# A change to a kernel

A Trainium2 kernel in raw Bass. Each change is traced through the code before it is run; then its result is given, and at the end why.

## The inputs

From the reference program:

~~~python
D_MODEL = 1024
BATCH = 1
SEQ = 512
DEPTH = 2
CHUNK = 64
N_META = 16
N_A_LAYERS = DEPTH // 2
N_B_LAYERS = DEPTH - N_A_LAYERS
S5_GROUP = 16
S5_GROUPS = D_MODEL // S5_GROUP
S5_STATE = 64
S5_MIN_STEP = 1e-3
S5_MAX_STEP = 1e-1
N_HEADS = 16
N_KV_HEADS = 4
HEAD_DIM = 64
GQ = N_HEADS // N_KV_HEADS
WINDOW = 128
WINDOW_CHUNKS = WINDOW // CHUNK
FFN_DIM = 2816
CONV_WIDTH = 3
RMS_EPS = 1e-6
NEG_INF = -1e30
kernel_name = 'yoco_s5_swa_sink_convffn_meta'
_drawn_inputs = setup_inputs
def setup_inputs(seed: int = 0) -> dict:
    key = jax.random.key(seed)
    ks = jax.random.split(key, 24)
    nrm = jax.random.normal
    f32 = jnp.float32
    D, F, G, P, Hc = D_MODEL, FFN_DIM, S5_GROUPS, S5_STATE, S5_GROUP
    qd, kvd = N_HEADS * HEAD_DIM, 2 * N_KV_HEADS * HEAD_DIM
    n_idx = jnp.arange(P, dtype=f32)
    return {
        'x': nrm(ks[0], (BATCH, SEQ, D), f32),
        'meta': nrm(ks[1], (N_META, D), f32),
        's5_norm': 1.0 + 0.02 * nrm(ks[2], (N_A_LAYERS, D), f32),
        's5_lambda_re': -0.5 + 0.01 * nrm(ks[3], (N_A_LAYERS, G, P), f32),
        's5_lambda_im': math.pi * n_idx + 0.01 * nrm(ks[4], (N_A_LAYERS, G, P), f32),
        's5_log_step': jax.random.uniform(ks[5], (N_A_LAYERS, G), f32, math.log(S5_MIN_STEP), math.log(S5_MAX_STEP)),
        's5_b_re': nrm(ks[6], (N_A_LAYERS, G, P, Hc), f32) * (2 * Hc) ** -0.5,
        's5_b_im': nrm(ks[7], (N_A_LAYERS, G, P, Hc), f32) * (2 * Hc) ** -0.5,
        's5_c_re': nrm(ks[8], (N_A_LAYERS, G, Hc, P), f32) * (2 * P) ** -0.5,
        's5_c_im': nrm(ks[9], (N_A_LAYERS, G, Hc, P), f32) * (2 * P) ** -0.5,
        's5_d': nrm(ks[10], (N_A_LAYERS, D), f32),
        's5_w_glu': nrm(ks[11], (N_A_LAYERS, D, 2 * D), f32) * D ** -0.5,
        'kv_norm': 1.0 + 0.02 * nrm(ks[12], (D,), f32),
        'w_kv': nrm(ks[13], (D, kvd), f32) * D ** -0.5,
        'attn_norm': 1.0 + 0.02 * nrm(ks[14], (N_B_LAYERS, D), f32),
        'w_q': nrm(ks[15], (N_B_LAYERS, D, qd), f32) * D ** -0.5,
        'sinks': 0.5 * nrm(ks[16], (N_B_LAYERS, N_HEADS), f32),
        'w_o': nrm(ks[17], (N_B_LAYERS, qd, D), f32) * qd ** -0.5,
        'ffn_norm': 1.0 + 0.02 * nrm(ks[18], (DEPTH, D), f32),
        'ffn_w_up': nrm(ks[19], (DEPTH, D, 2 * F), f32) * D ** -0.5,
        'ffn_conv': nrm(ks[20], (DEPTH, CONV_WIDTH, 2 * F), f32) * CONV_WIDTH ** -0.5,
        'ffn_w_down': nrm(ks[21], (DEPTH, F, D), f32) * F ** -0.5,
        'final_norm': 1.0 + 0.02 * nrm(ks[22], (D,), f32),
    }
def setup_inputs(seed=0):
    import zlib
    import numpy as np
    out = dict(_drawn_inputs(seed))
    spreads = {}
    factors = {'s5_norm': 5.671,
     's5_lambda_re': 8.0,
     's5_b_re': 2.898,
     's5_b_im': 2.92,
     's5_c_re': 2.888,
     's5_c_im': 2.876,
     'kv_norm': 8.0,
     'attn_norm': 8.0,
     'sinks': 4.288,
     'ffn_norm': 2.784,
     'final_norm': 2.825}
    for name, (base, spread) in spreads.items():
        noise = np.random.default_rng([zlib.crc32(name.encode()), seed]).standard_normal(out[name].shape)
        drawn = base * np.exp(spread * noise) if base else spread * noise
        out[name] = __import__('jax').numpy.asarray(drawn.astype(out[name].dtype))
    for name, factor in factors.items():
        out[name] = (out[name] * factor).astype(out[name].dtype)
    return out
~~~

## The kernel

This version passes the check below. Parts that the changes do not touch are left out, as marked.

~~~python
from contextlib import ExitStack
import numpy as np
import concourse.bass as bass
from concourse import mybir
F32 = mybir.dt.float32
F32R = mybir.dt.float32r
I32 = mybir.dt.int32
ACT = mybir.ActivationFunctionType
ALU = mybir.AluOpType
AX = mybir.AxisListType
P = 128
D = 1024
SEQ = 512
META = 16
L = SEQ + META
HALF = L // 2
KD = D // P
FFN = 2816
KF = FFN // P
EPS = 1e-6
G, S, HC = 64, 64, 16
# ... lines 22 to 27 stand in the diff
NQ = NCH + 1
BAND = 2 * CH
KEYS = BAND + META
HD = 64
HEADS = 16
# ... lines 33 to 48 left out
class Chain:
    def __init__(self, eng, sem):
        self.eng, self.sem, self.base, self.moving, self.k = eng, sem, 0, None, 0
    def did(self, ins):
        self.k += 1
        ins.then_inc(self.sem, 1)
        return self.value()
# ... lines 56 to 60 left out
    def sync(self):
        self.eng.wait_ge(self.sem, self.value())
    def link(self, ins):
        self.did(ins)
        self.sync()
# ... lines 66 to 71 left out
def trunk(nc, x, meta, s5_norm, s5_lambda_re, s5_lambda_im, s5_log_step, s5_b_re, s5_b_im, s5_c_re, s5_c_im,
# ... lines 73 to 78 left out
    def at(name, col, cols, dtype=F32):
        assert first + col + cols <= last, name
        return nc.alloc_sbuf_tensor_at(name, [P, cols], dtype, offset=4 * (first + col))
# ... lines 82 to 84 left out
        def put(self, name, cols, dtype=F32):
            assert self.col + cols <= self.end, (name, self.col + cols - self.end)
            t = at(name, self.col, cols, dtype)
            self.col += (cols + 7) // 8 * 8
            return t
    W_RAW, W_SPL = 2 * KS * P, 4 * KS * P
    Z_K = 0
    Z_H = Z_K + 616
    Z_RAW = Z_H + KD * L
    Z_SPL = Z_RAW + W_RAW
    Z_A = Z_SPL + W_SPL
    Z_B = Z_A + 2 * KD * L
    Z_C = Z_B + 2 * KF * L
    C_COLS = last - first - Z_C
    z = Zone(Z_K, Z_H - Z_K)
    ident = z.put("ident", P)
# ... lines 101 to 111 left out
    raw = at("raw", Z_RAW, W_RAW)[:].rearrange("p (b c) -> p b c", b=2)
    zs = Zone(Z_SPL, W_SPL)
    w_hi = zs.put("w_hi", W_SPL // 2, F32R)[:].rearrange("p (b c) -> p b c", b=2)
    w_lo = zs.put("w_lo", W_SPL // 2, F32R)[:].rearrange("p (b c) -> p b c", b=2)
    tiles = lambda t, n: t[:].rearrange("p (k n) -> p k n", k=n)
    za = Zone(Z_A, 2 * KD * L)
    xa_hi = tiles(za.put("xa_hi", KD * L, F32R), KD)
    xa_lo = tiles(za.put("xa_lo", KD * L, F32R), KD)
    zb = Zone(Z_B, 2 * KF * L)
    act_hi = tiles(zb.put("act_hi", KF * L, F32R), KF)
    act_lo = tiles(zb.put("act_lo", KF * L, F32R), KF)
    f32 = lambda ap: ap.bitcast(F32)
    def tile_of(t, m, a=0, b=L):
        return t[:, m, a:b] if isinstance(m, int) else t[:, bass.ds(m, 1), a:b].rearrange("p a n -> p (a n)")
    def column(t, m):
        return t[:, m:m + 1] if isinstance(m, int) else t[:, bass.ds(m, 1)]
# ... lines 128 to 134 stand in the diff
            for r in range(2)]
# ... lines 136 to 157 stand in the diff
    pi = zp.put("pm_int", P, I32)
    lst = zp.put("lst", 2)
    stp = zp.put("stp", 2)
    se = {n: zp.put("se_" + n, 2) for n in ("a", "b", "c", "d")}
    sei = zp.put("se_int", 2, I32)
    g5row = zp.put("g5row", TH)
# ... lines 164 to 167 left out
    win_t = zh.put("win_t", 2 * 2 * 4 * TH)[:].rearrange("p (b r q t h) -> p b r q t h", b=2, r=2, q=4, t=T)
    win = zh.put("win", 2 * 2 * 4 * P)[:].rearrange("p (b r q s) -> p b r q s", b=2, r=2, q=4)
    zr = Zone(Z_RAW, W_RAW)
    bbar = [zr.put(f"bbar{r}", PAIRS * HC)[:].rearrange("p (q h) -> p q h", q=PAIRS) for r in range(2)]
# ... lines 172 to 177 stand in the diff
    zs = Zone(Z_SPL, W_SPL)
    kern = zs.put("kern", 2 * 8 * TH)[:].rearrange("p (b q c) -> p b q c", b=2, q=8)
    zs = Zone(Z_SPL + 4 * TH * 7, W_SPL - 4 * TH * 7)
    bpad = [zs.put(f"bpad{r}", PAIRS * 2 * HC)[:].rearrange("p (q g h) -> p q g h", q=PAIRS, g=2) for r in range(2)]
    zc = Zone(Z_C, C_COLS)
    rinv = zc.put("rinv", L)
# ... lines 184 to 192 left out
    zc = Zone(Z_C + 3 * L + 2 * L, 2 * (L + 2) + 2 * L + L)
# ... lines 194 to 198 left out
    zb = Zone(Z_B, 2 * KF * L)
# ... lines 200 to 205 left out
    za = Zone(Z_A, 2 * KD * L)
# ... lines 207 to 213 left out
    za = Zone(Z_A, 2 * KD * L)
# ... lines 215 to 222 left out
    with ctx:
        sem = lambda name: ctx.enter_context(nc.semaphore(name))
# ... lines 225 to 227 left out
        raw_landed = [sem("raw_landed0"), sem("raw_landed1")]
        hi_done, lo_done, slab_used = sem("hi_done"), sem("lo_done"), sem("slab_used")
        act_chain, dve_chain, pool_chain = sem("act_chain"), sem("dve_chain"), sem("pool_chain")
        consts_set, x_in, par_in, rows_in, b_in, c_in, g5_in, d_in, xt_in = (
            sem(n) for n in ("consts_set", "x_in", "par_in", "rows_in", "b_in", "c_in", "g5_in", "d_in", "xt_in"))
        angles_ready, sincos_ready, par_ready, ssq5_ready, rst5_ready, xn_ready = (
            sem(n) for n in ("angles_ready", "sincos_ready", "par_ready", "ssq5_ready", "rst5_ready", "xn_ready"))
        s5_full = sem("s5_full")
# ... lines 236 to 242 stand in the diff
        glu_x_hi = sem("glu_x_hi")
        glu_sig, glu_mul, ubuf_zero = sem("glu_sig"), sem("glu_mul"), sem("ubuf_zero")
        RES = ("glu", "dn0", "o", "dn1")
        h_done, sq_done, acc_zero, acc_done, x_hi_done, x_lo_done = (
            {p: sem(f"{n}_{p}") for p in RES} for n in ("h_done", "sq_done", "acc_zero", "acc_done", "x_hi_done",
                                                        "x_lo_done"))
        stat_full, stat_read, rinv_ready = (
            {p: sem(f"{n}_{p}") for p in ("glu", "dn0", "o")} for n in ("stat_full", "stat_read", "rinv_ready"))
        UPS = ("up0", "up1")
        up_evicted, tap_done, conv_gate, silu_done, act_done, act_hi_done, act_lo_done = (
            {p: sem(f"{n}_{p}") for p in UPS} for n in ("up_evicted", "tap_done", "conv_gate", "silu_done", "act_done",
                                                        "act_hi_done", "act_lo_done"))
        dint_set, dist_abs, dist_set, pads_zero = (sem(n) for n in ("dint_set", "dist_abs", "dist_set", "pads_zero"))
        kv_evicted, v_full, v_copied, kv_written, k_in, v_in = (
            sem(n) for n in ("kv_evicted", "v_full", "v_copied", "kv_written", "k_in", "v_in"))
        xq_hi_done, xq_lo_done, q_evicted, scores_done, m_ready, exp_done, rden_ready, p_ready = (
            sem(n) for n in ("xq_hi_done", "xq_lo_done", "q_evicted", "scores_done", "m_ready", "exp_done",
                             "rden_ready", "p_ready"))
        pt_full, pt_copied, pv_done, ao_hi_done, ao_lo_done = (
            sem(n) for n in ("pt_full", "pt_copied", "pv_done", "ao_hi_done", "ao_lo_done"))
        hg_done, ot_full, ot_copied, fin_full, fin_rms, fin_rinv, scaled_act, scaled_dve, written = (
# ... lines 264 to 273 stand in the diff
        def full_wait(eng, name):
            eng.wait_ge(s5_full, fill_of[name] + 1)
        def copied_wait(eng, name):
            n = fill_of[name]
            eng.wait_ge(s5_free[n % 4], n // 4 + 1)
        def frees(ins, name):
            ins.then_inc(s5_free[fill_of[name] % 4], 1)
        @block.sync
        def _(sp):
            dma = sp.dma_start
            dma(pm["lr"][0:PAIRS, :], s5_lambda_re[0].rearrange("(q t) s -> q (t s)", t=2)).then_inc(par_in, 16)
            dma(pm["li"][0:PAIRS, :], s5_lambda_im[0].rearrange("(q t) s -> q (t s)", t=2)).then_inc(par_in, 16)
            dma(lst[0:PAIRS, :], s5_log_step[0].rearrange("(q t) -> q t", t=2)).then_inc(par_in, 16)
            dma(xc[0:2, :], meta.rearrange("(c t) d -> c (t d)", t=T)).then_inc(x_in, 16)
            dma(xc[2:NC, :], x[0].rearrange("(c t) d -> c (t d)", t=T)).then_inc(x_in, 16)
            for t in range(T):
                dma(g5row[0:G, t * HC:(t + 1) * HC], s5_norm[0].rearrange("(g h) -> g h", g=G)).then_inc(g5_in, 16)
            for n, g in enumerate((ffn_norm[0], kv_norm, attn_norm[0], ffn_norm[1], final_norm)):
                dma(grow[n * KD:(n + 1) * KD, :], g.rearrange("(k p) -> k p", p=P)).then_inc(rows_in, 16)
# ... lines 293 to 295 left out
            dma(sinkrow[:, :], sinks[0].partition_broadcast(P)).then_inc(rows_in, 16)
            for r, b in enumerate((s5_b_re, s5_b_im)):
                dma(braw[r], b[0].rearrange("(q t) s h -> (t s) q h", t=2)).then_inc(b_in, 16)
            for r, c in enumerate((s5_c_re, s5_c_im)):
                for t in range(2):
                    dma(craw[r][:, :, t, :],
                        c[0].rearrange("g h s -> (g h) s").rearrange("(r q) s -> q r s", r=KD)).then_inc(c_in, 16)
# ... lines 303 to 312 stand in the diff
                for t in range(T):
                    for g2 in range(2):
                        dma(toep[t * HC:(t + 1) * HC, 16 * b:16 * (b + 1), t * HC:TH].rearrange(
                                "p (q g) c -> p q g c", g=2)[:, :, g2],
                            kern[g2 * HC:(g2 + 1) * HC, b % 2, :, 0:TH - t * HC]).then_inc(toep_in[b], 16)
            def load(buf, src, nk, split):
                if split is not None:
# ... lines 320 to 327 stand in the diff
                with sp.Fori(start, turns) as i:
                    cols = [sp.snap(i * (2 * P) + c) for c in (0, other, P, other + P)]
                    split = [sp.snap(i * 4 + (base + n - 1)) for n in range(4)]
                    for n in range(4):
                        load(n % 2, w[:, :, bass.ds(cols[n], P)], KD, split[n])
            def down(w, base):
                with sp.Fori(0, KD) as i:
                    col = sp.snap(i * P)
# ... lines 336 to 408 left out
        def _(act):
            chain = Chain(act, act_chain)
            run = nc.scalar.activation
# ... lines 412 to 426 left out
            for t in range(T):
                if t >= 2:
                    chain.wait(chain.value() - 1)
# ... lines 430 to 432 left out
            run(ssq5[0:NC, :], ssq5[0:NC, :], ACT.Sqrt, scale=1.0 / D, bias=eps[0:NC, :]).then_inc(ssq5_ready, 1)
            act.wait_ge(rst5_ready, 1)
            for t in range(T):
                run(xn[0:NC, :, t, :], xc[0:NC, t * D:(t + 1) * D].rearrange("c (g h) -> c g h", g=G), ACT.Copy,
                    scale=rst5[0:NC, t:t + 1]).then_inc(xn_ready, 1)
            for r in range(2):
                name = f"c{r}"
                full_wait(act, name)
                for t in range(2):
                    part = slice(t * S, (t + 1) * S)
                    ins = run(cpow[r][part, :, 0, :].rearrange("p (b x) h -> p b x h", b=2),
# ... lines 444 to 474 stand in the diff
                    full_wait(act, f"t{k - 2}")
                for half in range(2):
                    ins = run(gy[0:NC, k % 2].rearrange("c t (b g h) -> c b g t h", b=2, h=HC)[:, half],
# ... lines 478 to 491 stand in the diff
                    act.wait_ge(acc_done[p], m - 1)
                run(sq[:, par, :], tile_of(h, m), ACT.Square).then_inc(sq_done[p], 1)
                if g is not None:
                    mi = m if isinstance(m, int) else act.snap(m)
                    run(tile_of(xa_hi, mi), tile_of(h, mi), ACT.Copy, scale=column(gain(g), mi)
                        ).then_inc(x_hi_done[p], 1)
            def rms(p):
                act.wait_ge(stat_full[p], 1)
                run(halves(rinv[:, :]), acc_of(3), ACT.Sqrt, scale=1.0 / D, bias=eps[:, :]).then_inc(stat_read[p], 1)
            def gate(m, par):
# ... lines 502 to 504 left out
                run(halves(sig[:, par, :]), acc_of(2 * par + 1), ACT.Sigmoid).then_inc(glu_sig, 1)
# ... lines 506 to 639 left out
            if runs("dn1"):
# ... lines 641 to 644 left out
                for n in (0, 2):
                    run(otok[:, n, :], otok[:, n, :], ACT.Copy, scale=rinv[:, n:n + 1]).then_inc(scaled_act, 1)
        @block.tensor
        def _(pe):
            mm, tr = nc.tensor.matmul, nc.tensor.transpose
            def begin(name):
                n = fill_of[name]
                if n >= 4:
                    pe.wait_ge(s5_free[n % 4], n // 4)
                return slot[n % 4]
            pe.wait_ge(consts_set, 1)
            pe.wait_ge(par_ready, 1)
            pe.wait_ge(g5_in, 16 * T)
            pe.wait_ge(rows_in, 16 * 7)
# ... lines 659 to 664 stand in the diff
                ins = tr(ps[:, 0, 232 + n * 4 * KF:232 + (n + 1) * 4 * KF], crow[0:4 * KF, n * P:(n + 1) * P],
                         ident[0:4 * KF, 0:4 * KF])
            ins.then_inc(s5_full, 1)
            pe.wait_ge(c_in, 64)
            for r in range(2):
                ps = begin(f"c{r}")
# ... lines 671 to 673 left out
                ins.then_inc(s5_full, 1)
            pe.wait_ge(xn_ready, T)
            for b in range(8):
                ps = begin(f"u{b}")
                for n in range(8):
                    ins = tr(ps[:, n // 4, (n % 4) * NC:(n % 4 + 1) * NC], xn[0:NC, 8 * b + n].rearrange("c t h -> c (t h)"),
# ... lines 680 to 685 stand in the diff
                    for q in range(4):
# ... lines 687 to 709 stand in the diff
                    q = 8 * b + n
                    for r in range(2):
# ... lines 712 to 725 stand in the diff
                ps = begin(f"y{k}")
                for n in range(8):
                    g, u = 8 * k + n, 2 * k + n // 4
                    if n % 4 == 0:
                        pe.wait_ge(zpad_ready, u + 1)
                    o = ps[0:NC, n // 4, (n % 4) * TH:(n % 4 + 1) * TH]
                    mm(o, u5[:, g, :], toep[:, g, :], start=True, stop=False)
                    for r in range(2):
                        ins = mm(o, zpad[:, u % 3, (n // 2) % 2, n % 2, r, :],
                                 cpow[r][:, g // 2, 1:T + 1, :].rearrange("p k h -> p (k h)"),
                                 start=False, stop=r == 1)
                    if n == 3:
                        ins.then_inc(zpad_used, 1)
                ins.then_inc(s5_full, 1)
            def operand(k):
                copied_wait(pe, f"y{k}")
                ps = begin(f"t{k}")
# ... lines 743 to 754 stand in the diff
                for k in range(nk):
                    if ready is not None:
                        ready(k)
                    for n, (w, xx) in enumerate(((w_hi, x_hi), (w_hi, x_lo), (w_lo, x_hi))):
                        for half, (a, b) in enumerate(((0, cut), (cut, L))):
                            ins = mm(slot[dst][:, half, 0:b - a], w[:, buf, k * P:(k + 1) * P], xx[:, k0 + k, a:b],
# ... lines 761 to 823 left out
            def attention():
# ... lines 825 to 852 left out
                def heads(j, hp, e, ahead):
# ... lines 854 to 868 left out
                    def product(t):
                        pe.wait_ge(pt_copied, hp * GRP + (t + 1))
                        for n in range(GRP):
                            blk = GRP * t + n
                            for half in range(2):
                                part = slice(half * HD, (half + 1) * HD)
# ... lines 875 to 950 left out
        def _(dve):
            chain = Chain(dve, dve_chain)
            tt, ts, stt = nc.vector.tensor_tensor, nc.vector.tensor_scalar, nc.vector.scalar_tensor_tensor
            copy = nc.vector.tensor_copy
# ... lines 955 to 972 left out
            def cmul(o, a, b, tmp):
                tt(o[0], a[0], b[0], ALU.mult)
                tt(tmp[0], a[1], b[1], ALU.mult)
                tt(o[1], a[0], b[1], ALU.mult)
                chain.did(tt(tmp[1], a[1], b[0], ALU.mult))
                chain.sync()
                tt(o[0], o[0], tmp[0], ALU.subtract)
                chain.did(tt(o[1], o[1], tmp[1], ALU.add))
                chain.sync()
# ... lines 982 to 1024 left out
            nc.vector.reciprocal(rst5[0:NC, :], ssq5[0:NC, :]).then_inc(rst5_ready, 1)
            full_wait(dve, "par")
            ps = fslot("par")
            for r in range(2):
                copy(lpow[r][:, 1, :], ps[:, 0, r * PAIRS:(r + 1) * PAIRS])
# ... lines 1030 to 1035 stand in the diff
                copy(sink[part, :], sinkrow[part, :].rearrange("p (a b) -> p a b", b=2)[:, :, half])
            last = copy(conv_w[:, :], ps[:, 0, 232:232 + 12 * KF])
# ... lines 1038 to 1055 stand in the diff
                    ins = copy(bpad[r][part, :, g2, :], bbar[r][part, :, :])
            ins.then_inc(bpad_ready, 1)
            def in_map(b):
                if b >= 2:
                    full_wait(dve, f"w{b - 2}")
# ... lines 1061 to 1067 stand in the diff
                tt(o[1], lp[0], bb[1], ALU.mult)
                link(tt(tmp[1], lp[1], bb[0], ALU.mult))
                tt(o[0], o[0], tmp[0], ALU.subtract)
                tt(o[1], o[1], tmp[1], ALU.add).then_inc(win_t_ready, 1)
                dve.wait_ge(win_t_ready, b + 1)
            dve.wait_ge(xn_ready, T)
            in_map(0)
            in_map(1)
            for b in range(8):
                full_wait(dve, f"u{b}")
                g8 = slice(8 * b, 8 * b + 8)
                frees(tt(u5[:, g8, :].rearrange("p (a g) c -> p a g c", a=2),
# ... lines 1080 to 1110 stand in the diff
                for half in range(2):
                    view = lambda t: t[:, k, :].rearrange("p (c b t) -> p b t c", b=2, t=T // 2)[:, half]
# ... lines 1113 to 1128 stand in the diff
                tt(hm, acc_of(e), hm, ALU.add).then_inc(h_done[p], 1)
                if g is not None:
                    dve.wait_ge(x_hi_done[p], m + 1)
                    stt(tile_of(xa_lo, m), tile_of(h, m), column(gain(g), m), f32(tile_of(xa_hi, m)),
                        ALU.mult, ALU.subtract).then_inc(x_lo_done[p], 1)
            def inverse_rms(p, scaled=False):
# ... lines 1135 to 1137 left out
                if scaled:
                    ts(rinv8[:, :], rinv[:, :], HD ** -0.5, None, ALU.mult).then_inc(rinv_ready[p], 1)
# ... lines 1140 to 1155 left out
            def up(p, l, before):
# ... lines 1157 to 1178 left out
                par = [0]
# ... lines 1180 to 1191 left out
            def attention():
# ... lines 1193 to 1203 left out
                def q_out(hp, e):
# ... lines 1205 to 1207 left out
                    for x in range(2):
                        part = slice(x * HD, (x + 1) * HD)
# ... lines 1210 to 1291 left out
        def _(pool):
            chain = Chain(pool, pool_chain)
            link = chain.link
            tt, ts, memset = nc.gpsimd.tensor_tensor, nc.gpsimd.tensor_scalar, nc.gpsimd.memset
# ... lines 1296 to 1301 left out
            pool.wait_ge(consts_set, 1)
            link(tt(diag2[0:2 * HC, :], ident[0:2 * HC, 0:HC], ident[0:2 * HC, HC:2 * HC], ALU.add))
            tt(dskip[0:2 * HC], drow[0:2 * HC], diag2[0:2 * HC, None, :].to_broadcast([2 * HC, PAIRS, HC]), ALU.mult
               ).then_inc(dskip_ready, 1)
# ... lines 1306 to 1318 stand in the diff
                link(tt(o[0], o[0], tmp, ALU.add))
# ... lines 1320 to 1335 stand in the diff
                   ).then_inc(lo_done, 1)
            def add_square(p, m, par):
                pool.wait_ge(sq_done[p], m + 1)
                if isinstance(m, int) and m == 0:
# ... lines 1340 to 1342 left out
                tt(acc[:, :], acc[:, :], sq[:, par, :], ALU.add).then_inc(acc_done[p], 1)
# ... lines 1344 to 1380 left out
            def down(p, base, nxt):
                def tile(m, e, last):
                    if is0(m):
                        pool.wait_ge(act_done[{"dn0": "up0", "dn1": "up1"}[p]], KF)
                        if p == "dn0":
                            pool.wait_ge(stat_full["glu"], 1)
                            d = dint[:, :].rearrange("p (n j) -> p n j", n=NQ)
                            for half in range(2):
                                part = slice(half * CH, (half + 1) * CH)
# ... lines 1390 to 1476 left out
~~~

## The check

Each version is built for the chip and then run in the instruction-level simulator with its race detector on. The run must end, and the outputs must be finite and agree with the reference within bounds. A version can fail by a data race, a semaphore race, a deadlock, NaN or inf, wrong values, a read of memory that it has not written, or a refusal by the build. The simulator fills memory that was never written with NaN and refuses most reads of bytes that still belong to an earlier tile. The race detector takes semaphore waits and drains, with what follows from them, as order. Queue order serves between TensorE's matmuls and transposes, except in the row-tile case below; on another engine it does not order a compute instruction's write after an earlier compute instruction's read, whatever the distance. It also counts as data races, when nothing orders them, two engines on one PSUM bank and 32-partition quadrant, reads included; two matmuls from different row tiles of one tiling mode into one bank and quadrant; and two Pool instructions in which different Q7 cores both read or both write the same 16 partitions, the cores being counted from each operand's start partition. A wait on an engine's compute instruction covers its earlier compute instructions. Most reads of SBUF or PSUM bytes last written under another tensor's name are refused, padding included.

## Change 1, to the kernel above

~~~diff
--- before.py
+++ after.py
@@ -22,6 +22,7 @@
 T = 8
 NC = L // T
 PAIRS = G // 2
+NV = NC - 1
 TH = T * HC
 CH = 64
 NCH = SEQ // CH
@@ -128,7 +129,6 @@
     za = Zone(Z_A, 2 * KD * L)
     xc = za.put("xc", T * D)
     za = Zone(Z_A, 2 * KD * L)
-    xt = za.put("xt", 5 * D)
     zb = Zone(Z_B, 2 * KF * L)
     u5 = zb.put("u5", G * NC)[:].rearrange("p (g c) -> p g c", g=G)
     cpow = [zb.put(f"cpow{r}", PAIRS * (T + 1) * HC)[:].rearrange("p (q k h) -> p q k h", q=PAIRS, k=T + 1)
@@ -136,22 +136,23 @@
     toep = zb.put("toep", G * TH)[:].rearrange("p (g c) -> p g c", g=G)
     xn = at("xn", Z_B + G * NC + 2 * PAIRS * (T + 1) * HC, G * TH)[:].rearrange(
         "p (g t h) -> p g t h", g=G, t=T)
-    dtmp = [zb.put(f"dtmp{n}", 512) for n in range(2)]
-    ptmp = zb.put("ptmp", 4 * (T + 1) * HC)
+    zpad = zb.put("zpad", 3 * 8 * NC)[:].rearrange("p (u q g r c) -> p u q g r c", u=3, q=2, g=2, r=2)
+    Z_ZPAD = zb.col - 3 * 8 * NC
+    ltmp = [at(f"ltmp{n}", Z_ZPAD + 512 * n, 512) for n in range(2)]
+    xt = at("xt", Z_B + G * NC + 2 * PAIRS * (T + 1) * HC, 4 * D)
+    xt_meta = at("xt_meta", Z_B + G * NC + PAIRS * (T + 1) * HC, D)
+    dtmp = [at(f"dtmp{n}", Z_A + 14 * L + 520 * n, 520) for n in range(2)]
     zc = Zone(Z_C, C_COLS)
-    zst = zc.put("zst", 2 * PAIRS * NC)[:].rearrange("p (q r c) -> p q r c", q=PAIRS, r=2)
+    phase = zc.put("phase", PAIRS * 2 * NV)[:].rearrange("p (q r c) -> p q r c", q=PAIRS, r=2)
+    zrot = zc.put("zrot", 2 * 8 * NV)[:].rearrange("p (b q r c) -> p b q r c", b=2, q=4, r=2)
     gy = zc.put("gy", 2 * T * P)[:].rearrange("p (b t c) -> p b t c", b=2, t=T)
     lpow = [zc.put(f"lpow{r}", PAIRS * (T + 1))[:].rearrange("p (k q) -> p k q", k=T + 1) for r in range(2)]
     coef = [zc.put(f"coef{r}", PAIRS) for r in range(2)]
-    l8a = zc.put("l8a", 2 * PAIRS)[:].rearrange("p (q r) -> p q r", r=2)
-    l8b = zc.put("l8b", 2 * PAIRS)[:].rearrange("p (q r) -> p q r", r=2)
-    st1 = zc.put("st1", 2 * PAIRS)[:].rearrange("p (q r) -> p q r", r=2)
-    st2 = zc.put("st2", 2 * PAIRS)[:].rearrange("p (q r) -> p q r", r=2)
+    rho = zc.put("rho", PAIRS)
+    ph = [zc.put(f"ph{n}", 2 * PAIRS)[:].rearrange("p (r q) -> p r q", r=2) for n in range(2)]
     gain5 = zc.put("gain5", G)
     ssq5 = zc.put("ssq5", T)
     rst5 = zc.put("rst5", T)
-    zpad = at("zpad", Z_B + G * NC + 2 * PAIRS * (T + 1) * HC + G * TH, 3 * 8 * NC)[:].rearrange(
-        "p (u q g r c) -> p u q g r c", u=3, q=2, g=2, r=2)
     zp = Zone(Z_C, 2 * PAIRS * NC)
     pm = {n: zp.put("pm_" + n, P) for n in ("lr", "li", "ar", "ai", "r", "th", "n", "s", "c", "a", "b", "d",
                                             "lbr", "lbi", "cr", "ci")}
@@ -172,6 +173,7 @@
     dskip = zr.put("dskip", PAIRS * HC)[:].rearrange("p (q h) -> p q h", q=PAIRS)
     drow = zr.put("drow", PAIRS * HC)[:].rearrange("p (q h) -> p q h", q=PAIRS)
     diag2 = zr.put("diag2", HC)
+    ptmp = zr.put("ptmp", 4 * T * HC)
     zs = Zone(Z_SPL, W_SPL)
     braw = [zs.put(f"braw{r}", PAIRS * HC)[:].rearrange("p (q h) -> p q h", q=PAIRS) for r in range(2)]
     craw = [zs.put(f"craw{r}", KD * 2 * S)[:].rearrange("p (r t s) -> p r t s", r=KD, t=2) for r in range(2)]
@@ -236,7 +238,7 @@
         s5_free = [sem(f"s5_free{n}") for n in range(4)]
         lpow_ready, cpow_ready, dskip_ready, toep_zero = (
             sem(n) for n in ("lpow_ready", "cpow_ready", "dskip_ready", "toep_zero"))
-        win_t_ready, scan_done, kern_d_ready = (sem(n) for n in ("win_t_ready", "scan_done", "kern_d_ready"))
+        win_t_ready, kern_d_ready = (sem(n) for n in ("win_t_ready", "kern_d_ready"))
         bpad_ready, zpad_zero, zpad_ready, zpad_used = (
             sem(n) for n in ("bpad_ready", "zpad_zero", "zpad_ready", "zpad_used"))
         toep_in = [sem(f"toep_in{b}") for b in range(4)]
@@ -264,10 +266,11 @@
             sem(n) for n in ("hg_done", "ot_full", "ot_copied", "fin_full", "fin_rms", "fin_rinv", "scaled_act",
                              "scaled_dve", "written"))
         block = ctx.enter_context(nc.Block())
-        fills = (["par", "c0", "c1"] + [f"u{b}" for b in range(8)]
-                 + [name for b in range(8) for name in (f"w{b}", f"v{b}")]
-                 + [f"g{b}" for b in range(4)] + [f"h{k}" for k in range(KD)]
-                 + ["y0"] + [name for k in range(1, KD) for name in (f"y{k}", f"t{k - 1}")] + [f"t{KD - 1}"])
+        fills = ["par", "c0", "c1"] + [f"u{b}" for b in range(8)]
+        for b in range(8):
+            fills += [f"w{b}", f"v{b}"] + [f"g{b // 2}"] * (b % 2 == 0)
+            fills += [f"y{b - 2}"] * (b >= 2) + [f"t{b - 3}"] * (b >= 3)
+        fills += ["y6", "t5", "y7", "t6", "h0", "h1", "h2", "h3", "t7", "h4", "h5", "h6", "h7"]
         fill_of = {name: n for n, name in enumerate(fills)}
         fslot = lambda name: slot[fill_of[name] % 4]
         N_FILLS = [len([n for n in range(len(fills)) if n % 4 == k]) for k in range(4)]
@@ -303,10 +306,6 @@
             for g2 in range(2):
                 dma(drow[g2 * HC:(g2 + 1) * HC], s5_d[0].rearrange("(q g h) -> g q h", g=2, h=HC)[g2].partition_broadcast(HC)
                     ).then_inc(d_in, 16)
-            full_wait(sp, "u7")
-            dma(xt[:, 0:4 * D].rearrange("p (n d) -> p n d", n=4), x[0].rearrange("(n p) d -> p n d", p=P)
-                ).then_inc(xt_in, 16)
-            dma(xt[0:META, 4 * D:5 * D], meta).then_inc(xt_in, 16)
             sp.wait_ge(toep_zero, 1)
             for b in range(4):
                 sp.wait_ge(kern_d_ready, b + 1)
@@ -320,8 +319,12 @@
                     sp.wait_ge(hi_done, split)
                     sp.wait_ge(lo_done, split)
                 dma(raw[:, buf, 0:nk * P].rearrange("p (k c) -> p k c", k=nk), src).then_inc(raw_landed[buf], 16)
+            sp.wait_ge(win_t_ready, 8)
             load(0, glu_v[:, :, 0:P], KD, None)
             load(1, glu_v[:, :, D:D + P], KD, None)
+            full_wait(sp, "y3")
+            dma(xt[:, :].rearrange("p (n d) -> p n d", n=4), x[0].rearrange("(n p) d -> p n d", p=P)).then_inc(xt_in, 16)
+            dma(xt_meta[0:META, :], meta).then_inc(xt_in, 16)
             load(0, glu_v[:, :, P:2 * P], KD, 1)
             load(1, glu_v[:, :, D + P:D + 2 * P], KD, 2)
             def two_streams(w, start, turns, other, base):
@@ -444,31 +447,18 @@
                               fslot(name)[part, :, :].rearrange("p b (x t h) -> p b x t h", t=2, h=HC)[:, :, :, t, :],
                               ACT.Copy, scale=(1.0, -1.0)[r])
                 frees(ins, name)
-            for b in range(8):
+            def input_map(b):
                 name = f"w{b}"
                 full_wait(act, name)
-                ins = run(win[:, b % 2].rearrange("p r q s -> p r (q s)"), fslot(name)[:, :, :], ACT.Copy)
-                frees(ins, name)
-            for b in range(4):
+                frees(run(win[:, b % 2].rearrange("p r q s -> p r (q s)"), fslot(name)[:, :, :], ACT.Copy), name)
+            def kernels(b):
                 name = f"g{b}"
                 full_wait(act, name)
                 if b >= 2:
                     act.wait_ge(toep_in[b - 2], 32 * T)
                 frees(run(kern[0:2 * HC, b % 2].rearrange("p (a q) c -> p a (q c)", a=2), fslot(name)[0:2 * HC, :, :],
                           ACT.Copy), name)
-            for k in range(KD):
-                name = f"h{k}"
-                full_wait(act, name)
-                run(h[:, k, 0:META + 2 * P], fslot(name)[:, 0, 0:META + 2 * P], ACT.Copy)
-                frees(run(h[:, k, META + 2 * P:L], fslot(name)[:, 1, 0:2 * P], ACT.Copy), name)
-            def glu_operand(k):
-                name = f"t{k}"
-                full_wait(act, name)
-                for half in range(2):
-                    ins = run(xa_hi[:, k, :].rearrange("p (c b t) -> p b t c", b=2, t=T // 2)[:, half],
-                              fslot(name)[:, half, 0:4 * NC].rearrange("p (t c) -> p t c", t=4), ACT.Copy)
-                ins.then_inc(glu_x_hi, 1)
-            for k in range(KD):
+            def gelu(k):
                 name = f"y{k}"
                 full_wait(act, name)
                 if k >= 2:
@@ -478,14 +468,39 @@
                               fslot(name)[0:NC, half, :].rearrange("p (g t h) -> p g t h", g=4, t=T),
                               ACT.Gelu_apprx_tanh)
                 frees(ins, name)
-                if k == 0:
-                    for b in range(4):
-                        act.wait_ge(toep_in[b], 32 * T)
-                    act.wait_ge(raw_landed[0], 16)
-                    run(w_hi[:, 0, 0:KD * P], raw[:, 0, 0:KD * P], ACT.Copy).then_inc(hi_done, 1)
-                if k >= 1:
-                    glu_operand(k - 1)
-            glu_operand(KD - 1)
+            def glu_operand(k):
+                name = f"t{k}"
+                full_wait(act, name)
+                for half in range(2):
+                    ins = run(xa_hi[:, k, :].rearrange("p (c b t) -> p b t c", b=2, t=T // 2)[:, half],
+                              fslot(name)[:, half, 0:4 * NC].rearrange("p (t c) -> p t c", t=4), ACT.Copy)
+                ins.then_inc(glu_x_hi, 1)
+            def stream(k):
+                name = f"h{k}"
+                full_wait(act, name)
+                run(h[:, k, 0:META + 2 * P], fslot(name)[:, 0, 0:META + 2 * P], ACT.Copy)
+                frees(run(h[:, k, META + 2 * P:L], fslot(name)[:, 1, 0:2 * P], ACT.Copy), name)
+            for b in range(8):
+                input_map(b)
+                if b % 2 == 0:
+                    kernels(b // 2)
+                if b >= 2:
+                    gelu(b - 2)
+                if b >= 3:
+                    glu_operand(b - 3)
+            gelu(6)
+            glu_operand(5)
+            gelu(7)
+            glu_operand(6)
+            for b in range(4):
+                act.wait_ge(toep_in[b], 32 * T)
+            act.wait_ge(raw_landed[0], 16)
+            run(w_hi[:, 0, 0:KD * P], raw[:, 0, 0:KD * P], ACT.Copy).then_inc(hi_done, 1)
+            for k in (0, 2):
+                stream(k)
+            glu_operand(7)
+            for k in (4, 6):
+                stream(k)
             def residual(p, m, par, g):
                 act.wait_ge(h_done[p], m + 1)
                 if not isinstance(m, int) or m >= 2:
@@ -659,6 +674,8 @@
             ps = begin("par")
             for n, name in enumerate(("lbr", "lbi", "cr", "ci")):
                 tr(ps[:, 0, n * PAIRS:(n + 1) * PAIRS], pm[name][0:PAIRS, :], ident[0:PAIRS, 0:PAIRS])
+            for n, name in enumerate(("r", "c", "s")):
+                tr(ps[:, 1, n * PAIRS:(n + 1) * PAIRS], pm[name][0:PAIRS, :], ident[0:PAIRS, 0:PAIRS])
             tr(ps[:, 0, 128:128 + G], g5row[0:G, :], ident[0:G, 0:G])
             tr(ps[:, 0, 192:192 + 5 * KD], grow[0:5 * KD, :], ident[0:5 * KD, 0:5 * KD])
             for n in range(3):
@@ -680,6 +697,8 @@
                              ident[0:NC, 0:NC])
                 ins.then_inc(s5_full, 1)
             for b in range(8):
+                copied_wait(pe, f"u{b}")
+            def input_map(b):
                 pe.wait_ge(win_t_ready, b + 1)
                 ps = begin(f"w{b}")
                 for r in range(2):
@@ -687,23 +706,18 @@
                         ins = tr(ps[:, r, q * P:(q + 1) * P],
                                  win_t[:, b % 2, r, q].rearrange("p t h -> p (t h)"), ident[:, :])
                 ins.then_inc(s5_full, 1)
+            def additions(b):
                 copied_wait(pe, f"w{b}")
-                if b == 0:
-                    for n in range(8):
-                        copied_wait(pe, f"u{n}")
                 ps = begin(f"v{b}")
                 for q in range(4):
                     for r in range(2):
                         for t in range(2):
-                            col = ((q % 2) * 2 + r) * (NC - 1)
-                            ins = mm(ps[t * S:(t + 1) * S, q // 2, col:col + NC - 1],
+                            col = ((q % 2) * 2 + r) * NV
+                            ins = mm(ps[t * S:(t + 1) * S, q // 2, col:col + NV],
                                      win[:, b % 2, r, q, t * S:(t + 1) * S],
-                                     u5[:, 2 * (4 * b + q) + t, 0:NC - 1], start=True, stop=True)
+                                     u5[:, 2 * (4 * b + q) + t, 0:NV], start=True, stop=True)
                 ins.then_inc(s5_full, 1)
-            copied_wait(pe, "c0")
-            copied_wait(pe, "c1")
-            pe.wait_ge(bpad_ready, 1)
-            for b in range(4):
+            def kernels(b):
                 pe.wait_ge(cpow_ready, 2 * b + 2)
                 ps = begin(f"g{b}")
                 for n in range(8):
@@ -712,14 +726,6 @@
                         ins = mm(ps[0:2 * HC, n // 4, (n % 4) * TH:(n % 4 + 1) * TH],
                                  bpad[r][:, q].rearrange("p g h -> p (g h)"),
                                  cpow[r][:, q, 0:T, :].rearrange("p k h -> p (k h)"), start=r == 0, stop=r == 1)
-                ins.then_inc(s5_full, 1)
-            pe.wait_ge(xt_in, 32)
-            for k in range(KD):
-                ps = begin(f"h{k}")
-                tr(ps[:, 0, 0:META], xt[0:META, 4 * D + k * P:4 * D + (k + 1) * P], ident[0:META, 0:META])
-                for n in range(4):
-                    col = (META, META + P, 0, P)[n]
-                    ins = tr(ps[:, n // 2, col:col + P], xt[:, n * D + k * P:n * D + (k + 1) * P], ident[:, :])
                 ins.then_inc(s5_full, 1)
             def outputs(k):
                 pe.wait_ge(toep_in[k // 2], 32 * T)
@@ -743,12 +749,36 @@
                 for t in range(T):
                     ins = tr(ps[:, t // 4, (t % 4) * NC:(t % 4 + 1) * NC], gy[0:NC, k % 2, t, :], ident[0:NC, 0:NC])
                 ins.then_inc(s5_full, 1)
-            pe.wait_ge(scan_done, NC - 1)
-            outputs(0)
-            for k in range(1, KD):
-                outputs(k)
-                operand(k - 1)
-            operand(KD - 1)
+            def stream(k):
+                ps = begin(f"h{k}")
+                tr(ps[:, 0, 0:META], xt_meta[0:META, k * P:(k + 1) * P], ident[0:META, 0:META])
+                for n in range(4):
+                    col = (META, META + P, 0, P)[n]
+                    ins = tr(ps[:, n // 2, col:col + P], xt[:, n * D + k * P:n * D + (k + 1) * P], ident[:, :])
+                ins.then_inc(s5_full, 1)
+            for b in range(8):
+                input_map(b)
+                additions(b)
+                if b == 0:
+                    copied_wait(pe, "c0")
+                    copied_wait(pe, "c1")
+                    pe.wait_ge(bpad_ready, 1)
+                if b % 2 == 0:
+                    kernels(b // 2)
+                if b >= 2:
+                    outputs(b - 2)
+                if b >= 3:
+                    operand(b - 3)
+            outputs(6)
+            operand(5)
+            outputs(7)
+            operand(6)
+            pe.wait_ge(xt_in, 32)
+            for k in range(4):
+                stream(k)
+            operand(7)
+            for k in range(4, KD):
+                stream(k)
             def slab(s, buf, dst, x_hi, x_lo, k0=0, nk=KD, opens=True, closes=True, ready=None, cut=HALF):
                 pe.wait_ge(hi_done, s + 1)
                 pe.wait_ge(lo_done, s + 1)
@@ -1030,6 +1060,8 @@
                 copy(coef[r][:, :], ps[:, 0, (2 + r) * PAIRS:(3 + r) * PAIRS])
                 nc.vector.memset(lpow[r][:, 0, :], 1.0 - r)
             copy(gain5[:, :], ps[:, 0, 128:128 + G])
+            copy(rho[:, :], ps[:, 1, 0:PAIRS])
+            copy(ph[0], ps[:, 1, PAIRS:3 * PAIRS].rearrange("p (r q) -> p r q", r=2))
             copy(gains[:, :], ps[:, 0, 192:192 + 5 * KD])
             for half in range(2):
                 part = slice(half * CH, (half + 1) * CH)
@@ -1038,18 +1070,15 @@
             frees(last, "par")
             copied_wait(dve, "par")
             for n in (1, 2, 4):
-                tmp = [dtmp[r][:, 0:n * PAIRS].rearrange("p (k q) -> p k q", k=n) for r in range(2)]
+                tmp = [ltmp[r][:, 0:n * PAIRS].rearrange("p (k q) -> p k q", k=n) for r in range(2)]
                 cmul([lpow[r][:, n + 1:2 * n + 1, :] for r in range(2)], [lpow[r][:, 1:n + 1, :] for r in range(2)],
                      [lpow[r][:, n:n + 1, :].to_broadcast([P, n, PAIRS]) for r in range(2)], tmp)
-            nc.vector.memset(zst[:, :, :, 0], 0.0)
-            for r in range(2):
-                copy(l8a[:, :, r], lpow[0][:, T, :])
-                ins = ts(l8b[:, :, r], lpow[1][:, T, :], (-1.0, 1.0)[r], None, ALU.mult)
-            ins.then_inc(lpow_ready, 1)
+            tt(rho[:, :], rho[:, :], rho[:, :], ALU.mult).then_inc(lpow_ready, 1)
+            dve.wait_ge(lpow_ready, 1)
             dve.wait_ge(b_in, 32)
             cmul([bbar[r][:, :, :] for r in range(2)],
                  [coef[r][:, :, None].to_broadcast([P, PAIRS, HC]) for r in range(2)], braw,
-                 [dtmp[r][:, :].rearrange("p (q h) -> p q h", q=PAIRS) for r in range(2)])
+                 [ltmp[r][:, :].rearrange("p (q h) -> p q h", q=PAIRS) for r in range(2)])
             for r in range(2):
                 for g2 in range(2):
                     part = slice(g2 * S, (g2 + 1) * S)
@@ -1061,7 +1090,7 @@
                 lp = [lpow[r][:, T - 1::-1, 4 * b:4 * b + 4].rearrange("p t q -> p q t")[:, :, :, None]
                       .to_broadcast([P, 4, T, HC]) for r in range(2)]
                 bb = [bbar[r][:, 4 * b:4 * b + 4, None, :].to_broadcast([P, 4, T, HC]) for r in range(2)]
-                tmp = [dtmp[r][:, :].rearrange("p (q t h) -> p q t h", q=4, t=T) for r in range(2)]
+                tmp = [dtmp[r][:, 0:512].rearrange("p (q t h) -> p q t h", q=4, t=T) for r in range(2)]
                 o = [win_t[:, b % 2, r] for r in range(2)]
                 tt(o[0], lp[0], bb[0], ALU.mult)
                 tt(tmp[0], lp[1], bb[1], ALU.mult)
@@ -1080,31 +1109,61 @@
                          fslot(f"u{b}")[:, :, 0:4 * NC].rearrange("p a (g c) -> p a g c", g=4),
                          gain5[:, g8].rearrange("p (a g) -> p a g", a=2)[:, :, :, None].to_broadcast([P, 2, 4, NC]),
                          ALU.mult), f"u{b}")
-            for b in range(8):
-                full_wait(dve, f"v{b}")
-                frees(copy(zst[:, 4 * b:4 * b + 4, :, 1:NC].rearrange("p (a q) r c -> p a (q r) c", a=2),
-                           fslot(f"v{b}")[:, :, 0:4 * (NC - 1)].rearrange("p a (x c) -> p a x c", x=4)), f"v{b}")
-                if b + 2 < 8:
-                    in_map(b + 2)
-            copied_wait(dve, "v7")
-            chain.sync()
-            for c in range(NC - 1):
-                cur, nxt = zst[:, :, :, c], zst[:, :, :, c + 1]
-                tt(st1, l8a, cur, ALU.mult)
-                link(tt(st2, l8b, cur[:, :, 1::-1], ALU.mult))
-                link(tt(st1, st1, st2, ALU.add))
-                tt(nxt, nxt, st1, ALU.add).then_inc(scan_done, 1)
-                dve.wait_ge(scan_done, c + 1)
-            def pad_states(u):
-                if u >= 3:
-                    if (u - 3) % 2 == 0:
-                        dve.wait_ge(zpad_used, (u - 3) // 2 + 1)
-                    else:
-                        full_wait(dve, f"y{(u - 3) // 2}")
-                for g2 in range(2):
-                    part = slice(g2 * S, (g2 + 1) * S)
-                    ins = copy(zpad[part, u % 3, :, g2], zst[part, 2 * u:2 * u + 2])
-                ins.then_inc(zpad_ready, 1)
+            for n in range(3):
+                if n < 2:
+                    chain.did(tt(rho[:, :], rho[:, :], rho[:, :], ALU.mult))
+                src = [ph[n % 2][:, r, :] for r in range(2)]
+                dst = [ph[1 - n % 2][:, r, :] for r in range(2)] if n < 2 else [phase[:, :, r, 0] for r in range(2)]
+                cmul(dst, src, src, [dtmp[r][:, 0:PAIRS] for r in range(2)])
+            def phases(q0):
+                pq = phase[:, q0:q0 + PAIRS // 2]
+                n = 1
+                while n < NV:
+                    m = min(n, NV - n)
+                    cmul([pq[:, :, r, n:n + m] for r in range(2)], [pq[:, :, r, 0:m] for r in range(2)],
+                         [pq[:, :, r, n - 1:n].to_broadcast([P, PAIRS // 2, m]) for r in range(2)],
+                         [dtmp[r][:, 0:m * PAIRS // 2].rearrange("p (q c) -> p q c", c=m) for r in range(2)])
+                    n += m
+            ab = [dtmp[r][:, :].rearrange("p (q r c) -> p q r c", q=4, r=2) for r in range(2)]
+            def turn(q0, n):
+                return [phase[:, q0:q0 + n, r, None, :].to_broadcast([P, n, 2, NV]) for r in range(2)]
+            def scan(b):
+                name, z = f"v{b}", zrot[:, b % 2]
+                full_wait(dve, name)
+                for a in range(2):
+                    cs, q2 = turn(4 * b + 2 * a, 2), slice(2 * a, 2 * a + 2)
+                    v = fslot(name)[:, a, 0:4 * NV].rearrange("p (q r c) -> p q r c", q=2, r=2)
+                    tt(ab[0][:, q2], v, cs[0], ALU.mult)
+                    ins = tt(ab[1][:, q2], v[:, :, 1::-1, :], cs[1], ALU.mult)
+                frees(ins, name)
+                copied_wait(dve, name)
+                tt(z[:, :, 0], ab[0][:, :, 0], ab[1][:, :, 0], ALU.add)
+                link(tt(z[:, :, 1], ab[0][:, :, 1], ab[1][:, :, 1], ALU.subtract))
+                for q in range(4):
+                    for r in range(2):
+                        ins = nc.vector.tensor_tensor_scan(
+                            z[:, q, r, :], rho[:, 4 * b + q:4 * b + q + 1].to_broadcast([P, NV]), z[:, q, r, :],
+                            0.0, ALU.mult, ALU.add)
+                chain.did(ins)
+            def states(b):
+                z, cs = zrot[:, b % 2], turn(4 * b, 4)
+                chain.sync()
+                tt(ab[0], z, cs[0], ALU.mult)
+                link(tt(ab[1], z[:, :, 1::-1, :], cs[1], ALU.mult))
+                for u in (2 * b, 2 * b + 1):
+                    if u >= 3:
+                        if (u - 3) % 2 == 0:
+                            dve.wait_ge(zpad_used, (u - 3) // 2 + 1)
+                        else:
+                            full_wait(dve, f"y{(u - 3) // 2}")
+                    q2 = slice(2 * (u % 2), 2 * (u % 2) + 2)
+                    for g2 in range(2):
+                        part = slice(g2 * S, (g2 + 1) * S)
+                        o = zpad[part, u % 3, :, g2]
+                        tt(o[:, :, 0, 1:NC], ab[0][part, q2, 0], ab[1][part, q2, 0], ALU.subtract)
+                        ins = tt(o[:, :, 1, 1:NC], ab[0][part, q2, 1], ab[1][part, q2, 1], ALU.add)
+                    ins.then_inc(zpad_ready, 1)
+                dve.wait_ge(zpad_ready, 2 * b + 2)
             def glu_x_low(k):
                 name = f"t{k}"
                 dve.wait_ge(glu_x_hi, k + 1)
@@ -1113,16 +1172,29 @@
                     ins = tt(view(xa_lo), fslot(name)[:, half, 0:4 * NC].rearrange("p (t c) -> p t c", t=4),
                              f32(view(xa_hi)), ALU.subtract)
                 frees(ins, name)
+            def stream(k):
+                name = f"h{k}"
+                full_wait(dve, name)
+                copy(h[:, k, 0:META + 2 * P], fslot(name)[:, 0, 0:META + 2 * P])
+                frees(copy(h[:, k, META + 2 * P:L], fslot(name)[:, 1, 0:2 * P]), name)
+            phases(0)
             dve.wait_ge(zpad_zero, 1)
-            for u in range(3):
-                pad_states(u)
-            for k in range(KD):
-                for u in (2 * k + 3, 2 * k + 4):
-                    if u < 2 * KD:
-                        pad_states(u)
-                if k >= 1:
-                    glu_x_low(k - 1)
-            glu_x_low(KD - 1)
+            for b in range(8):
+                if b == 4:
+                    phases(PAIRS // 2)
+                scan(b)
+                if b + 2 < 8:
+                    in_map(b + 2)
+                if b >= 3:
+                    glu_x_low(b - 3)
+                states(b)
+            glu_x_low(5)
+            glu_x_low(6)
+            for k in (1, 3):
+                stream(k)
+            glu_x_low(7)
+            for k in (5, 7):
+                stream(k)
             def update(p, m, e, g, last_slab):
                 dve.wait_ge(slab_used, last_slab)
                 hm = halves(tile_of(h, m))
@@ -1306,13 +1378,13 @@
             pool.wait_ge(lpow_ready, 1)
             copied_wait(pool, "c0")
             copied_wait(pool, "c1")
-            for b in range(8):
+            def output_maps(b):
                 q4 = slice(4 * b, 4 * b + 4)
                 c0 = [cpow[r][:, q4, 0, None, :].to_broadcast([P, 4, T, HC]) for r in range(2)]
                 lp = [lpow[r][:, 1:T + 1, q4].rearrange("p k q -> p q k")[:, :, :, None].to_broadcast([P, 4, T, HC])
                       for r in range(2)]
                 o = [cpow[r][:, q4, 1:T + 1, :] for r in range(2)]
-                tmp = ptmp[:, 0:4 * T * HC].rearrange("p (q k h) -> p q k h", q=4, k=T)
+                tmp = ptmp[:, :].rearrange("p (q k h) -> p q k h", q=4, k=T)
                 tt(o[0], c0[0], lp[0], ALU.mult)
                 link(tt(tmp, c0[1], lp[1], ALU.mult))
                 tt(o[1], c0[1], lp[0], ALU.mult)
@@ -1320,16 +1392,23 @@
                 link(tt(tmp, c0[0], lp[1], ALU.mult))
                 tt(o[1], o[1], tmp, ALU.subtract).then_inc(cpow_ready, 1)
                 pool.wait_ge(cpow_ready, b + 1)
+            def skip(b):
+                copied_wait(pool, f"g{b}")
+                kd = kern[0:2 * HC, b % 2, :, 0:HC]
+                tt(kd, kd, dskip[0:2 * HC, 8 * b:8 * (b + 1), :], ALU.add).then_inc(kern_d_ready, 1)
+            output_maps(0)
+            output_maps(1)
+            pool.wait_ge(bpad_ready, 1)
+            memset(zpad, 0.0).then_inc(zpad_zero, 1)
             for b in range(8):
                 copied_wait(pool, f"u{b}")
             memset(toep[:, :, :], 0.0).then_inc(toep_zero, 1)
-            pool.wait_ge(win_t_ready, 8)
-            memset(zpad, 0.0).then_inc(zpad_zero, 1)
             pool.wait_ge(dskip_ready, 1)
-            for b in range(4):
-                copied_wait(pool, f"g{b}")
-                kd = kern[0:2 * HC, b % 2, :, 0:HC]
-                tt(kd, kd, dskip[0:2 * HC, 8 * b:8 * (b + 1), :], ALU.add).then_inc(kern_d_ready, 1)
+            for b in range(2, 8):
+                output_maps(b)
+                if b % 2 == 0:
+                    skip(b // 2 - 1)
+            skip(3)
             def low(s, buf, nk):
                 pool.wait_ge(hi_done, s + 1)
                 tt(w_lo[:, buf, 0:nk * P], raw[:, buf, 0:nk * P], f32(w_hi[:, buf, 0:nk * P]), ALU.subtract
~~~

### Trace

1. Hunks in order.
- `NV = NC - 1` = 65.
- `xt` leaves Z_A; `dtmp`/`ptmp` leave zone B; `zpad` becomes a zone-B entry with `ltmp` under it. `xt` and `xt_meta` lie over `toep`/`cpow[1]`, `dtmp` over the end of Z_A.
- Zone C: `zst`, `l8a`, `l8b`, `st1`, `st2` go; `phase`, `zrot`, `rho`, `ph` come. `ptmp` moves to Z_RAW.
- `scan_done` goes; `fills` is reordered.
- SP: the `xt` loads move behind `y3`, the first weight loads behind `win_t_ready` 8.
- ACT, PE, DVE, Pool: the phases become one loop over b. The serial scan becomes rotate, `tensor_tensor_scan`, rotate back. DVE takes the odd `h` tiles.
- PE: three more transposes into bank 1 of "par".

2. Zone B columns: u5 64*66 = 4224, cpow 2*4608 = 9216, toep 8192, zpad 1584, sum 23216 of 2*22*528 = 23232. It fits. `ltmp` (1024) lies inside zpad. DVE last uses it in the bbar `cmul`; the Pool memset waits `bpad_ready`, which a later DVE instruction increments. All zpad bytes are then written under the name `zpad`.

3. Zone C: 4160 + 1040 + 2048 + 576 + 64 + 32 + 128 + 64 + 16 = 8128 columns against 7248 before. `first` and `last` are left out, so the limit cannot be formed. Z_RAW: 1024 + 512 + 512 + 16 + 512 = 2576. `bpad` must end within W_SPL, and 3584 + 2048 = 5632 = 4*KS*128 gives KS of at least 11, so W_RAW is at least 2816 and it fits.

4. Does `dtmp` collide in Z_A? It covers 14*528 = 7392 to 8432: the tail of `xc` (t = 7) and of xa_lo tiles 6 and 7. DVE first writes it in `in_map(0)` after `dve.wait_ge(xn_ready, T)`, so ACT has finished with `xc`. `glu_x_low(k)` for k up to 5 ends at 4224 + 6*528 = 7392, just below. Tiles 6 and 7 are written after `states(7)`, whose `dve.wait_ge(zpad_ready, 2 * b + 2)` covers the last reads of `ab`.

5. `xt` covers toep groups 0..31 (4096/128), which outputs 0 to 3 read. `full_wait(sp, "y3")` covers those reads, and PE had waited for `toep_in[0]` and `[1]`. The DMAs for blocks 2 and 3 go to groups 32 up. `xt_meta` covers `cpow[1]` pairs 0..7, read last by g0, y0 and y1; Pool wrote them before `cpow_ready` 2. Only rows 0:META are loaded and only these are transposed.

6. Raw: `load(0)` and `load(1)` overwrite bbar and more. SP has by then passed `kern_d_ready` 4, which Pool raises after `output_maps(7)`, so `ptmp`, `dskip` are finished; `win_t_ready` 8 ends the bbar reads. For `w_lo` over `bpad`: g3 is copied by ACT before hi_done, and Pool's `low` waits hi_done.

7. Is the scan right? `rho` is squared once before `lpow_ready` and twice in the loop: r^8. `ph` goes ph0, ph1, ph0, phase column 0: e^(8i·theta), if pm r, c, s hold modulus, cosine and sine; the lines computing them are left out. In `phases`, n runs 1, 2, 4, 8, 16, 32 and 64 with m = 1 last; column n+j = column j times column n-1, i.e. (j+1)+n steps. The largest temporary is 16*32 = 512 of 520.
With w_c = z_c·e^(-i·phi·c), w_(c+1) = rho·w_c + v_c·conj(phase[c]). Forward: re = vr·cos + vi·sin (ADD), im = vi·cos − vr·sin (SUBTRACT). Back: re = zr·cos − zi·sin, im = zi·cos + zr·sin. Both match the code. Output c goes to zpad column c+1; column 0 and the other partition half keep the memset zeros. Pairs 4b..4b+3 map to u = 2b, 2b+1 as `outputs` reads them.

8. Operands: `v` is the one PSUM input of its `tt`, the other is SBUF; patterns have at most three free dims, as `in_map` has. The half-partition writes use inputs and output on the same start. `rho` with step 0 is an SBUF read. The Trainium skill does not say more of the scan's operand form, apart from the quadrant rule, which holds here.

9. DVE hazards. In `scan(b)`, `ab` is written after the wait closing `states(b-1)`; z is read by the scan after `link`. `in_map(b+2)` reuses `dtmp` after that link and ends on `win_t_ready`. `states(b)` begins with `chain.sync()`, which covers the scan's `did`. `phases(16)` at b = 4 follows the wait of `states(3)` and precedes `scan(4)`. The `rho` updates are covered by the `cmul` syncs. zrot[b%2] was last read in `states(b-2)`, long waited for.

10. Fills: par 0, c0 1, c1 2, u0..u7 3-10, w0 11, v0 12, g0 13, w1 14, v1 15, w2 16, v2 17, g1 18, y0 19, w3 20, v3 21, y1 22, t0 23, w4 24, v4 25, g2 26, y2 27, t1 28, w5 29, v5 30, y3 31, t2 32, w6 33, v6 34, g3 35, y4 36, t3 37, w7 38, v7 39, y5 40, t4 41, y6 42, t5 43, y7 44, t6 45, h0-h3 46-49, t7 50, h4-h7 51-54. PE's calls come in this order.

11. Deadlock, first trips. `states(1)` at u = 3 waits `zpad_used` 1, the first half of y0. PE reaches y0 after w2 (win_t_ready 3, from DVE b = 0), v2 (needs g0 free, ACT), g1 (w1 free; cpow_ready 4 after Pool's skip(0)). y0 needs v1 free, done in `scan(1)` before `states(1)`, and `zpad_ready` 1. No cycle.
Middle: `states(5)`, u = 11, waits `zpad_used` 5 in y4. v6 needs v5 free (`scan(5)`), g3 needs y3 free (gelu 3) and cpow_ready 8 after skip(2), y4 needs t2 free: `glu_x_low(2)` precedes `states(5)`. That needs glu_operand(2), behind gelu(3); y3 needs zpad_ready 8 from `states(3)`.
Last: `states(7)`, u = 15, waits `zpad_used` 7 in y6, which needs w7 free, `toep_in[3]` and zpad_ready 13 from `states(6)`. t5 needs v7 free; t6 needs t4 free, both before it.
`states(6)` waits y5, fed by `states(5)`; v7 there needs g3, which ACT frees at b = 6 after `toep_in[1]`.

12. Tail: t7 needs h0 free (ACT `stream(0)`); h4 needs h1 (DVE); h5 needs h2 (ACT, before glu_operand(7)); h6 needs h3; h7 needs t7, freed by `glu_x_low(7)`, before DVE's `stream(5)`. ACT's wait for `raw_landed[0]` depends on SP, already past kern_d_ready 4. All clears.

13. Do readers of `h` see both writers? ACT's `stream(6)` precedes its gate, whose `glu_sig` increments cover it; ACT reads `h` only after `h_done`. The lines joining `glu_sig` to DVE's update are left out, as is PE's wait on N_FILLS. `win_t` and `win` under `h`, if zone H holds them, are read before PE's h0.

14. Buffers and other engines. `win[b%2]` is rewritten after w_b is full, which PE issues after v_(b-2). `kern[b%2]` waits `toep_in[b-2]`. `gy` waits t(k-2). `phase` over pm: PE's reads end at "par" full, and DVE's `copied_wait(dve, "par")` closes its own. PSUM slots change hands only through full and free counts; t slots pass from ACT to DVE on `glu_x_hi`.

15. Weighing: no failure emerges. The remaining doubts are the Zone C limit, the hidden pm values and the phase powers' rounding over 65 steps. The riskiest new access is `dtmp` over `xc` and xa_lo 6 and 7, closed by `dve.wait_ge(xn_ready, T)` and by the `zpad_ready` wait ending `states(7)`. The forecast is that the version will pass.

Verdict before the run: it passes the check (chance of passing: 80 in 100).

### Result

The version passed the check.

## Why change 1 passed

A near version failed with a data race:

~~~text
RaceCondition: Single-core race (core 0)
WRITE(dtmp0_75) without proper synchronization with prior op READ(dtmp0_75) which is DVE instruction #226, but this WRITE is only synchronized with DVE instructions through #225.
Prior Instruction I-6616 : DVE TensorTensor wait:S[dve_chain]>=82 out=[dt.float32@zpad_70_set+1:[[1584, 64], [264, 2], [1, 65]]] in=[dt.float32@dtmp0_75_set:[[520, 64], [130, 2], [1, 65]], dt.float32@dtmp1_76_set:[[520, 64], [130, 2], [1, 65]]] op=AluOpType.subtract 
[cut]
~~~

From that version to this one:

~~~diff
--- before.py
+++ after.py
@@ -1164,4 +1164,5 @@
                         ins = tt(o[:, :, 1, 1:NC], ab[0][part, q2, 1], ab[1][part, q2, 1], ALU.add)
                     ins.then_inc(zpad_ready, 1)
+                dve.wait_ge(zpad_ready, 2 * b + 2)
             def glu_x_low(k):
                 name = f"t{k}"
@@ -1185,7 +1186,7 @@
                 if b + 2 < 8:
                     in_map(b + 2)
-                states(b)
                 if b >= 3:
                     glu_x_low(b - 3)
+                states(b)
             glu_x_low(5)
             glu_x_low(6)
~~~

`scan(b)` rewrites `ab`, the two `dtmp` tensors, which the four subtract/add pairs of `states(b-1)` read last. The line that holds this is `dve.wait_ge(zpad_ready, 2 * b + 2)`. The second `zpad_ready` increment of each `states` call sits on its last add, so the wait covers every earlier read.

The near version lacked it. The message's prior read, DVE #226, subtracts one `dtmp` tensor from the other into `zpad` at +1. That offset, with both `dtmp` reads starting at offset 0, fits u = 0, 6 or 12, g2 = 0. Its wait on `dve_chain` is the `link` after the second product, which fits "only synchronized with DVE instructions through #225". The writer is not named; likely it is the `ab[0]` product of `scan(1)`.

The deciding rule comes from the check and the message: queue order on DVE does not order a write after an earlier read. The Trainium skill reports stale same-engine reads after a write; for this reverse order it reports no measurement, so harm on a chip is unsettled.

The order of the two calls matters too. In the near version `states(3)` comes before `glu_x_low(0)`, and at u = 7 it waits for `zpad_used` 3 in y2. y2 (fill 27) needs the slot of t0 (fill 23), which `glu_x_low(0)` frees: by the code a deadlock as well, though the message shown for that version is the race.

The trace in hindsight. Step 9 decided it: "`ab` is written after the wait closing `states(b-1)`" is the order that the near version lacked. Step 11 checked the call order at b = 5, where y4 (36) needs t2 (32); the same dependence first bites at b = 3, which it did not run. Steps 3, 7 and 13 rested on left-out lines: the Zone C limit, the `pm` values, and the link from `glu_sig` to DVE's update of `h`. The pass settles these for the simulator, along with the rounding of the phase powers within the check's bounds. It settles nothing about the chip.

To carry over. When a VectorE loop reuses scratch across iterations, find a semaphore wait that covers the last reads, or an explicit drain, between the last reads and the next iteration's first write. Then check that no wait in the iteration is fed by work which a later call in the same iteration must release.
